# A change to a kernel

A Trainium2 kernel in raw Bass for eight cores. Each change is traced through the code before it is run; then its result is given, and at the end why.

## The inputs

From the reference program:

~~~python
D_MODEL = 1024
BATCH = 8
SEQ = 2048
DEPTH = 1
EPS = 1e-6
MLA_HEADS = 8
MLA_NOPE = 64
MLA_ROPE = 32
MLA_VDIM = 64
MLA_Q_RANK = 384
MLA_KV_RANK = 256
MLA_QK = MLA_NOPE + MLA_ROPE
MLA_WIDTH = MLA_HEADS * MLA_VDIM
ROPE_THETA = 10000.0
Q_BLOCK = 128
GLA_HEADS = 4
GLA_DK = D_MODEL // 2
GLA_DV = D_MODEL
GLA_HK = GLA_DK // GLA_HEADS
GLA_HV = GLA_DV // GLA_HEADS
GLA_GATE_RANK = 16
GLA_GATE_NORM = 16.0
GLA_CHUNK = 64
SPLITS = (MLA_Q_RANK, MLA_KV_RANK, MLA_ROPE, MLA_WIDTH,
          GLA_DK, GLA_DK, GLA_DV, GLA_GATE_RANK, GLA_DV,
          D_MODEL, D_MODEL)
D_IN = sum(SPLITS)
def setup_inputs(seed: int = 0) -> dict:
    key = jax.random.key(seed)
    ks = jax.random.split(key, 20)
    def w(k, shape, fan_in):
        return jax.random.normal(k, shape, jnp.float32) * fan_in ** -0.5
    def gain(k, shape):
        return 1.0 + 0.02 * jax.random.normal(k, shape, jnp.float32)
    x = jax.random.normal(ks[0], (BATCH, SEQ, D_MODEL), jnp.float32)
    positions = (jnp.arange(SEQ, dtype=jnp.int32)[None, :]
                 + jax.random.randint(ks[1], (BATCH, 1), 0, 64, dtype=jnp.int32))
    return {
        'x': x,
        'positions': positions,
        'g_in': gain(ks[2], (DEPTH, D_MODEL)),
        'w_in': w(ks[3], (DEPTH, D_MODEL, D_IN), D_MODEL),
        'g_q': gain(ks[4], (DEPTH, MLA_Q_RANK)),
        'w_uq': w(ks[5], (DEPTH, MLA_Q_RANK, MLA_HEADS * MLA_QK), MLA_Q_RANK),
        'g_kv': gain(ks[6], (DEPTH, MLA_KV_RANK)),
        'w_ukv': w(ks[7], (DEPTH, MLA_KV_RANK, MLA_HEADS * (MLA_NOPE + MLA_VDIM)), MLA_KV_RANK),
        'w_gla_gate': w(ks[8], (DEPTH, GLA_GATE_RANK, GLA_DK), GLA_GATE_RANK),
        'b_gla_gate': 0.01 * jax.random.normal(ks[9], (DEPTH, GLA_DK), jnp.float32),
        'g_gla': gain(ks[10], (DEPTH, GLA_HV)),
        'w_proj_mla': w(ks[11], (DEPTH, MLA_WIDTH, D_MODEL), MLA_WIDTH),
        'w_proj_gla': w(ks[12], (DEPTH, GLA_DV, D_MODEL), GLA_DV),
        'w_out': w(ks[13], (DEPTH, D_MODEL, D_MODEL), D_MODEL),
        'g_final': gain(ks[14], (D_MODEL,)),
    }
~~~

## The kernel

This version passes the check below. Parts that the changes do not touch are left out, as marked.

~~~python
import math
import numpy as np
import concourse.bass as bass
import concourse.mybir as mybir
from concourse.bass_utils import run_bass_kernel_spmd
F32 = mybir.dt.float32
BF16 = mybir.dt.bfloat16
I32 = mybir.dt.int32
AF = mybir.ActivationFunctionType
ALU = mybir.AluOpType
DSZ = {F32: 4, BF16: 2, I32: 4}
S = 2048
D = 1024
NT = 16
NC4 = 4
EPS = 1e-6
DIN = 6320
# ... lines 18 to 23 stand in the diff
TWO_PI = 2 * math.pi
C1 = 6.28125
C2 = TWO_PI - C1
class Arena:
# ... lines 28 to 31 left out
        self.views = {F32: self.t}
    def at(self, off, dtype, n):
        sz = DSZ[dtype]
        assert off % 4 == 0 and off + n * sz <= self.nbytes, ("SBUF arena overflow", off, n * sz, self.nbytes)
# ... lines 36 to 42 stand in the diff
class Banks:
    def __init__(self, nc):
        self.full = [nc.alloc_semaphore(f"bank{b}_full") for b in range(8)]
        self.drained = [nc.alloc_semaphore(f"bank{b}_drained") for b in range(8)]
        self.n_full = [0] * 8
        self.n_drained = [0] * 8
        self.of = {}
    def take(self, key, b, drains=1, fills=1):
        before = self.n_drained[b]
        self.n_full[b] += fills
        self.n_drained[b] += drains
        self.of[key] = (b, self.n_full[b], before, self.n_drained[b])
class Engine:
# ... lines 56 to 58 left out
    def wait_ge(self, sem, value):
        if value > self.seen.get(sem.name, 0):
            self.seen[sem.name] = value
            self.e.wait_ge(sem, value)
BLOCKS = ("qg", "kg", "vg0", "vg1", "zg0", "zg1", "zm", "wpm", "gm0", "gm1", "pg0", "gg0", "pg1", "gg1", "wo0", "wo1")
def r3(ap, a):
    return ap.rearrange("p (a b) -> p a b", a=a)
def k3(dram2d):
    return dram2d.rearrange("(kc p) n -> p kc n", p=128)
PIECES = {"lat": 8, "sm": 8, "X1": 3, "X2": 3, "q": 3, "k": 2, "v": 4, "qg": 8, "kg": 8}
def group(key):
# ... lines 70 to 100 stand in the diff
    out = []
    fill, done, cost, total = [], 0, 0.0, 1.0
    def weight(u):
        p, c, hh, k = units[u]
        return 0.6 + 0.6 if k == 2 * c + 1 else 1.0
    ends = [v for v, (p, c, hh, k) in enumerate(units) if k == 2 * c + 1]
    for u in range(len(units) + 5):
        if u < len(units):
            if u % UNITS == 0:
# ... lines 110 to 116 stand in the diff
                        groups += [("q", p + 1, c), mine.pop(0), ("k", p + 1, c), ("v", p + 1, c)]
                groups += mine
                out += fill[done:]
                fill, done, cost = [f for g in groups for f in group(g)], 0, 0.0
# ... lines 121 to 146 left out
def order_gla():
    zg = [("zg", m, c) for c in range(NC4) for m in range(8)]
    zm = [("zm", m, c) for m in range(4) for c in range(NC4)]
    groups = zg + zm
# ... lines 151 to 166 left out
    return out + groups[done:]
def order_merge():
    return [(which, m, c) for which in ("ym", "yg") for m in range(8) for c in range(NC4)]
def build_program():
    nc = bass.Bass("TRN2", target_bir_lowering=False)
# ... lines 172 to 179 stand in the diff
    wblk_d = din("w_blocks", [len(BLOCKS) * 128, 4096])
    gq_d = din("g_q", [128, 3])
    wuq_d = din("w_uq", [128, 3 * 768])
    gkv_d = din("g_kv", [128, 2])
    wukv_d = din("w_ukv", [128, 2 * 1024])
# ... lines 185 to 189 left out
    A = Arena(nc, 212736)
    psum = nc.alloc_psum_tensor("psum", [128, 4096], F32)
    psum_b = psum.bitcast(BF16)
    B = Banks(nc)
    def bank(i):
        return psum[:, i * 512:(i + 1) * 512]
    def bank2(i):
        return r3(psum[:, i * 512:(i + 2) * 512], 2)
    def bank_b(i):
        return psum_b[:, i * 1024:(i + 1) * 1024]
    hT = r3(A.tile(BF16, 8 * S), 8)
    slots = [A.tile(BF16, 4096) for _ in range(4)]
    off_oT = (A.top + 63) // 64 * 64
    oT = r3(A.tile(BF16, 4 * S), 4)
    junk = A.tile(BF16, D)
    ident_b = A.tile(BF16, 128)
    ident_f = A.tile(F32, 128)
    ones_b = A.tile(BF16, 128)
    maskb = A.tile(BF16, 128)
    mask01 = A.tile(BF16, 128)
    eps_t = A.tile(F32, 1)
    half_t = A.tile(F32, 1)
# ... lines 212 to 217 stand in the diff
    nbg_t = A.tile(F32, 4)
    dec = r3(A.tile(F32, 4 * NT), 4)
    posi = A.tile(I32, NT)
    posf = A.tile(F32, NT)
    freqrow = A.tile(F32, 16)
    st0 = A.tile(F32, 3 * NT)
# ... lines 224 to 226 left out
    o_Q, o_V, o_PT, o_rc, o_K = 0, 16384, 28672, 34816, 38912
    o_cq, o_ckv, o_QR, o_wuq, o_wukv, o_qg, o_kg, o_end = 55296, 67584, 75776, 83968, 88576, 92672, 109056, 125440
    assert base + o_end <= A.nbytes, (base + o_end, A.nbytes)
    def at(off, dtype, n):
        return A.at(base + off, dtype, n)
    Qall = r3(at(o_Q, BF16, 4 * S), 4)
    alr = at(o_Q, F32, S)[96:128, :]
    wga = at(o_Q + 8192, F32, 512)[96:128, :]
    V = [r3(at(o_V + 6144 * i, BF16, NT * 192), NT) for i in range(2)]
    PT = [r3(at(o_PT + 2048 * i, BF16, 1024), 2) for i in range(NPT)]
    rc = [at(o_rc + 2048 * i, F32, 512) for i in range(2)]
    Kall = r3(at(o_K, BF16, 4 * S), 4)
    cqT = r3(at(o_cq, BF16, 3 * S), 3)
    ckvT = r3(at(o_ckv, BF16, 2 * S), 2)
    QR = [at(o_QR + 4096 * i, BF16, S) for i in range(2)]
    wuq = r3(at(o_wuq, BF16, 3 * 768), 3)
    wukv = r3(at(o_wukv, BF16, 2 * 1024), 2)
    qgT = r3(at(o_qg, BF16, 4 * S), 4)
# ... lines 245 to 260 stand in the diff
    gC = [at(o_K + 8192 + 2048 * i, F32, 512) for i in range(2)]
    rmask = at(o_K + 12288, F32, 512)
    kstt = [r3(at(o_K + 14336 + 512 * i, BF16, 256), 2) for i in range(2)]
    junk2 = [at(o_K + 15360 + 512 * i, BF16, 256) for i in range(2)]
    zu = [at(o_K + 1024 * i, BF16, 512) for i in range(3)]
# ... lines 266 to 282 left out
    FRONT, ATTN, GATES, GLA, MERGE = order_front(), order_attention(), order_gates(), order_gla(), order_merge()
# ... lines 284 to 288 left out
    def block_of(u):
        p, c, hh, k = UN[u]
        return (p * NC4 + c) * 2 + hh
    def block_ends(u):
# ... lines 293 to 312 stand in the diff
        elif st[0] == "PV" and block_ends(st[1]):
            n = block_of(st[1])
            B.take(("O", n), 6 + n % 2, fills=0)
    evac = {}
    for st in GATES:
# ... lines 318 to 323 left out
    for st in GLA:
        if st[0] in ("zg", "zm"):
# ... lines 326 to 337 left out
    for n, st in enumerate(MERGE):
# ... lines 339 to 341 left out
        for hf in range(2):
            B.take(("f", t, hf), 4 + hf + 2 * (t % 2))
    sem = nc.alloc_semaphore
    d_cq = [sem(f"d_cq{j}") for j in range(3)]
    d_ckv, d_sm = sem("d_ckv"), sem("d_sm")
    d_slot = [sem(f"d_slot{i}") for i in range(5)]
    d_wuq, d_wukv = sem("d_wuq"), sem("d_wukv")
    n_loads = [0] * 5
    W = {}
    def load(name, slot, after, kcn=8):
# ... lines 352 to 365 left out
    load("gg0", 0, ("zm", 3, 3))
    load("pg1", 1, ("y", "ym", 7, 3))
    load("gg1", 2, ("g", "ym", 3, 3))
    wcq = [r3(slots[0][:, 1024 * j:1024 * (j + 1)], 8) for j in range(3)]
# ... lines 370 to 378 stand in the diff
    v_kr1, v_kr, v_qr = sem("v_kr1"), sem("v_kr"), sem("v_qr")
    d_k0 = [sem(f"d_k0_{c}") for c in range(NC4)]
    d_q0 = [sem(f"d_q0_{c}") for c in range(NC4)]
    d_k1 = sem("d_k1")
    d_q = [None] + [sem(f"d_q{p}") for p in range(1, 4)]
    p_pv, a_rln, a_rc = sem("p_pv"), sem("a_rln"), sem("a_rc")
    d_wga, d_gla = sem("d_wga"), sem("d_gla")
    a_gexp, a_gln, v_scan, a_dec, a_gB, a_gC = (
        sem("a_gexp"), sem("a_gln"), sem("v_scan"), sem("a_dec"), sem("a_gB"), sem("a_gC"))
    v_qmul, v_kmul = sem("v_qmul"), sem("v_kmul")
    v_kst, a_sbf, a_oss, g_oms, g_ors = sem("v_kst"), sem("a_sbf"), sem("a_oss"), sem("g_oms"), sem("g_ors")
    v_zm, g_wg, v_yu, v_mT = sem("v_zm"), sem("g_wg"), sem("v_yu"), sem("v_mT")
    d_gfin = sem("d_gfin")
    d_wout = [sem("d_wout0"), sem("d_wout1")]
    d_xf = [sem(f"d_xf{i}") for i in range(NXB)]
    a_fss, a_fln, a_frs, v_oo = sem("a_fss"), sem("a_fln"), sem("a_frs"), sem("v_oo")
    d_out = [sem("d_out0"), sem("d_out1")]
    def full(key):
        b, n, _, _ = B.of[key]
        return B.full[b], n
    def drained(key):
        b, _, _, after = B.of[key]
        return B.drained[b], after
    LAST_O = [("O", 30), ("O", 31)]
    LAST_OT = ("ot", 2 * NT - 1)
# ... lines 404 to 439 stand in the diff
        engine.dma_start(out=ggl_t, in_=ggla_d).then_inc(d_gla, 16)
        for p in range(1, 4):
            if p >= 2:
                e.wait_ge(p_pv, UNITS * (p - 1))
            for h in range(2 * p, 2 * p + 2):
                for hf in range(2):
                    engine.dma_start(out=Qall[64 + 16 * hf:80 + 16 * hf, h % 4, :], in_=QR[hf][16 * h:16 * h + 16, :]).then_inc(d_q[p], 16)
        e.wait_ge(*drained(LAST_OT))
        engine.dma_start(out=gfin_bc, in_=gfin_d.to_broadcast([128, D])).then_inc(d_gfin, 16)
        for t in range(NXB):
            engine.dma_start(out=xf[t], in_=x_d[t * 128:(t + 1) * 128, :]).then_inc(d_xf[t], 16)
        for t in range(NT):
            e.wait_ge(v_oo, t + 1)
            if t == NT - 1:
                engine.dma_start(out=out_d[t * 128:(t + 1) * 128, 0:512], in_=oout[t % 2][:, 0:512]).then_inc(d_out[t % 2], 16)
                e.wait_ge(v_oo, t + 2)
                engine.dma_start(out=out_d[t * 128:(t + 1) * 128, 512:D], in_=oout[t % 2][:, 512:D]).then_inc(d_out[t % 2], 16)
# ... lines 457 to 459 left out
            if u < NT:
                engine.dma_start(out=xf[u % NXB], in_=x_d[u * 128:(u + 1) * 128, :]).then_inc(d_xf[u % NXB], 16)
        for k in range(2):
            e.wait_ge(d_out[k], 16 * (NT // 2 + k))
    def pool_program(engine):
        e = Engine(engine)
        TT = engine.tensor_tensor
        def load_slot(name):
            slot, _, _, dst, src, after = W[name]
            if after is not None:
                e.wait_ge(*full(after))
            engine.dma_start(out=dst, in_=src).then_inc(d_slot[slot], 16)
        engine.iota(iota_i, [[1, 128]], base=0, channel_multiplier=-1).then_inc(g_const, 1)
        for j in range(16):
            fj = float(np.float32(10000.0) ** np.float32(-j / 16.0))
            engine.memset(freqrow[:, j:j + 1], fj).then_inc(g_const, 1)
        for j in range(3):
# ... lines 477 to 505 stand in the diff
            e.wait_ge(*drained(("lat", 3, j)))
# ... lines 507 to 514 stand in the diff
        e.wait_ge(d_gla, 32)
        engine.tensor_scalar(out=nbg_t, in0=nbg_t, scalar1=-1.0, scalar2=None, op0=ALU.mult).then_inc(g_gcon, 1)
        load_slot("zg0")
        load_slot("zg1")
# ... lines 519 to 521 left out
        engine.memset(r3(rmask, 4)[:, :, 0:1], 0.0).then_inc(g_gcon, 1)
        load_slot("zm")
        load_slot("wpm")
        for u in range(2 * NT):
            ss = ss4[u % 2]
# ... lines 527 to 529 left out
            engine.tensor_scalar(out=ss[:, 2:4], in0=ss[:, 0:2], scalar1=1.0 / 256, scalar2=EPS, op0=ALU.mult, op1=ALU.add).then_inc(g_oms, 1)
            e.wait_ge(g_oms, u + 1)
            TT(out=ss[:, 4:6], in0=ss[:, 2:4], in1=mhalf[:, 0:2], op=ALU.pow).then_inc(g_ors, 1)
        load_slot("gm1")
        e.wait_ge(*drained(LAST_OT))
        load_slot("pg0")
        load_slot("gg0")
        def gains(name):
            slot, n, w = W[name][0:3]
            e.wait_ge(d_slot[slot], 16 * n)
            for par in range(2):
                half = w.rearrange("p (k two) n -> p k two n", two=2)[:, :, par, :]
                engine.tensor_scalar(out=half, in0=half, scalar1=ggl_t[:, par:par + 1], scalar2=None, op0=ALU.mult).then_inc(g_wg, 1)
        gains("pg0")
        e.wait_ge(v_zm, 16)
        for hf in range(2):
            i = BLOCKS.index(("wo0", "wo1")[hf])
            engine.dma_start(out=woutb[:, hf, :], in_=wblk_d[i * 128:(i + 1) * 128, :]).then_inc(d_wout[hf], 16)
# ... lines 548 to 550 left out
    def pe_program(engine):
        e = Engine(engine)
        def bank_free(key):
            b, _, before, _ = B.of[key]
            e.wait_ge(B.drained[b], before)
            return b
        def evacuated(key):
            e.wait_ge(*drained(key))
        def weights(name):
            slot, n, w = W[name][0:3]
            e.wait_ge(d_slot[slot], 16 * n)
# ... lines 562 to 570 stand in the diff
                c = key[1]
                sl = slice(c * 512, (c + 1) * 512)
                if kind == "sm":
                    e.wait_ge(d_sm, 16)
                    w = wsm[:, k, :]
                elif key[2] < 3:
                    e.wait_ge(d_cq[key[2]], 16)
                    w = wcq[key[2]][:, k, :]
# ... lines 579 to 585 stand in the diff
                c = key[1]
                c0 = 512 if kind == "X1" else 640
                e.wait_ge(v_w, 3)
# ... lines 589 to 592 left out
            elif kind == "q":
                _, p, c = key
# ... lines 595 to 599 left out
            elif kind == "k":
                _, p, c = key
# ... lines 602 to 606 left out
            elif kind == "v":
                _, p, c = key
# ... lines 609 to 616 left out
            else:
                _, l, c = key
# ... lines 619 to 624 left out
        for st in FRONT:
            if st[0] == "rtr":
                _, g, idx = st
                e.wait_ge(v_const, 2)
                e.wait_ge(a_sin, 2 * (g // 2) + idx + 1)
                b = bank_free(st)
                for k in range(4):
# ... lines 632 to 651 stand in the diff
                mm = engine.matmul(bank(b), lhsT=ones_b, rhs=sq[n_ones % 4], start=(j in (0, 3)), stop=(j in (2, 4)))
                n_ones += 1
                mm.then_inc(B.full[b] if j in (2, 4) else p_ones, 1)
        for st in ATTN:
            if st[0] == "S":
                u = st[1]
                p, c, hh, k2 = UN[u]
# ... lines 659 to 666 stand in the diff
                else:
                    e.wait_ge(d_q[p], 64)
                for m in range(2):
# ... lines 670 to 699 left out
        for st in GATES:
            if st[0] == "vg":
                _, t, hp = st
# ... lines 703 to 713 left out
        for st in GLA:
# ... lines 715 to 767 left out
        for st in MERGE:
            which, m, c = st
            sl = slice(c * 512, (c + 1) * 512)
# ... lines 771 to 789 left out
        for t in range(NT):
            e.wait_ge(v_mT, 28 + t // 4 + 1)
            for hf in range(2):
                e.wait_ge(d_wout[hf], 16)
# ... lines 794 to 797 left out
    def act_program(engine):
        e = Engine(engine)
        def filled(key):
            e.wait_ge(*full(key))
            return B.of[key][0]
# ... lines 803 to 816 stand in the diff
                for idx in range(2):
# ... lines 818 to 830 stand in the diff
                        e.wait_ge(*full(("norm", cc, jj)))
                    else:
# ... lines 833 to 856 stand in the diff
                dst = V[0][:, 4 * c:4 * c + 4, :].rearrange("p t (s e) -> p t s e", s=3)[:, :, 0:3:2, :]
                engine.activation(out=dst, in_=bank(b).rearrange("p (t s e) -> p t s e", t=4, s=2), func=AF.Copy).then_inc(B.drained[b], 1)
        for st in ATTN:
            if st[0] == "S":
# ... lines 861 to 868 left out
                engine.activation(out=PT[u % NPT][:, :, n0:512], in_=bank2(b)[:, :, n0:512], func=AF.Exp, scale=SCALE).then_inc(B.drained[b], 1)
# ... lines 870 to 887 left out
        for st in GATES:
            if st[0] == "vg" and evac[st] == "act":
                _, t, hp = st
                b = filled(st)
                engine.activation(out=vg[:, t, hp * 512:(hp + 1) * 512], in_=bank(b), func=AF.Copy).then_inc(B.drained[b], 1)
            elif st[0] == "gexp":
                _, c, l = st
# ... lines 895 to 916 left out
        for st in GLA:
# ... lines 918 to 950 left out
        for n, st in enumerate(MERGE):
# ... lines 952 to 973 left out
    def dve_program(engine):
        e = Engine(engine)
        def filled(key):
            e.wait_ge(*full(key))
            return B.of[key][0]
        def evacuated(key):
            e.wait_ge(*drained(key))
        TT, TS, STT, CP = engine.tensor_tensor, engine.tensor_scalar, engine.scalar_tensor_tensor, engine.tensor_copy
# ... lines 982 to 984 left out
        CP(out=ident_b, in_=ident_f).then_inc(v_const, 1)
# ... lines 986 to 989 left out
        CP(out=posf, in_=posi).then_inc(v_ang, 1)
        e.wait_ge(v_ang, 1)
        TT(out=r3(ang[0][:, 0:256], NT), in0=posf.unsqueeze(2).to_broadcast([128, NT, 16]), in1=freqrow.unsqueeze(1).to_broadcast([128, NT, 16]), op=ALU.mult).then_inc(v_ang, 1)
# ... lines 993 to 997 left out
        CP(out=ang[3], in_=ang_i[2]).then_inc(v_ang, 1)
        e.wait_ge(v_ang, 5)
        STT(out=ang[1], in0=ang[3], scalar=-C1, in1=ang[0], op0=ALU.mult, op1=ALU.add).then_inc(v_ang, 1)
        e.wait_ge(v_ang, 6)
        STT(out=ang[0], in0=ang[3], scalar=-C2, in1=ang[1], op0=ALU.mult, op1=ALU.add).then_inc(v_ang, 1)
# ... lines 1003 to 1006 left out
        TT(out=ang[1], in0=ang[0], in1=ang[2], op=ALU.add).then_inc(v_ang, 1)
        e.wait_ge(v_ang, 9)
        TT(out=ang[0], in0=ang[1], in1=ang[3], op=ALU.add).then_inc(v_ang, 1)
        e.wait_ge(v_ang, 10)
        TS(out=ang[1], in0=ang[0], scalar1=math.pi, scalar2=-math.pi, op0=ALU.min, op1=ALU.max).then_inc(v_ang, 1)
        def piece_done(key):
            kind = key[0]
            if kind == "X2":
                c = key[1]
                sl = slice(c * 512, (c + 1) * 512)
                for idx in range(2):
                    evacuated(("rtr", c, idx))
                if c > 0:
                    e.wait_ge(v_qr, 2 * c)
                b = filled(("X1", c))
                TT(out=ropet[0], in0=bank(b), in1=cosT[:, sl], op=ALU.mult)
                TT(out=ropet[3], in0=bank(b), in1=sinT[:, sl], op=ALU.mult).then_inc(B.drained[b], 1)
                b = filled(("X2", c))
                TT(out=ropet[1], in0=bank(b), in1=sinT[:, sl], op=ALU.mult)
                TT(out=ropet[2], in0=bank(b), in1=cosT[:, sl], op=ALU.mult).then_inc(B.drained[b], 1)
                evacuated(("X1", c))
                evacuated(("X2", c))
                TT(out=QR[0][:, sl], in0=ropet[0], in1=ropet[1], op=ALU.subtract).then_inc(v_qr, 1)
                TT(out=QR[1][:, sl], in0=ropet[2], in1=ropet[3], op=ALU.add).then_inc(v_qr, 1)
            elif kind in ("q", "k"):
                _, p, c = key
                sl = slice(c * 512, (c + 1) * 512)
                if p >= 2:
                    e.wait_ge(p_pv, UNITS * (p - 1))
                dst = Qall if kind == "q" else Kall
                i = 2 * (p % 2)
                b = filled(key)
                CP(out=dst[0:64, i, sl], in_=bank(b)[0:64, :])
                CP(out=dst[0:64, i + 1, sl], in_=bank(b)[64:128, :]).then_inc(B.drained[b], 1)
            elif kind == "v":
                _, p, c = key
                e.wait_ge(g_vones, 1 + p % 2)
                if p >= 2:
                    e.wait_ge(p_pv, UNITS * (p - 1))
                b = filled(key)
                dst = V[p % 2][:, 4 * c:4 * c + 4, :].rearrange("p t (s e) -> p t s e", s=3)[:, :, 0:3:2, :]
                CP(out=dst, in_=bank(b).rearrange("p (t s e) -> p t s e", t=4, s=2)).then_inc(B.drained[b], 1)
            elif kind in ("qg", "kg"):
                _, l, c = key
                b = filled(key)
                dst = qgT if kind == "qg" else kgT
                CP(out=dst[:, l, c * 512:(c + 1) * 512], in_=bank(b)).then_inc(B.drained[b], 1)
        for st in FRONT:
            if st[0] == "rtr":
# ... lines 1056 to 1104 stand in the diff
                p, c, hh, k2 = UN[ENDS[n_o]]
                vlo, slo = (0, 64) if hh == 0 else (64, 0)
                b = B.of["O", n_o][0]
                e.wait_ge(a_rc, n_o + 1)
                TT(out=oT[vlo:vlo + 64, p, c * 512:(c + 1) * 512], in0=bank(b)[vlo:vlo + 64, :], in1=rc[n_o % 2][slo:slo + 64, :], op=ALU.mult).then_inc(B.drained[b], 1)
# ... lines 1110 to 1112 left out
        for st in GATES:
            if st[0] == "vg" and evac[st] == "dve":
                _, t, hp = st
                b = filled(st)
                CP(out=vg[:, t, hp * 512:(hp + 1) * 512], in_=bank(b)).then_inc(B.drained[b], 1)
            elif st[0] == "scan":
                _, c, l = st
                j = 4 * c + l
                e.wait_ge(a_gln, j + 1)
                engine.tensor_tensor_scan(out=gA[j % 2], data0=rmask, data1=gB[j % 2], initial=0.0, op0=ALU.mult, op1=ALU.add).then_inc(v_scan, 1)
            elif st[0] == "gmul":
                _, c, l = st
                j = 4 * c + l
                sl = slice(c * 512, (c + 1) * 512)
# ... lines 1127 to 1133 left out
        for st in GLA:
            if st[0] == "zm":
                _, m, c = st
                evacuated(st)
                sl = oT[:, m, c * 512:(c + 1) * 512]
# ... lines 1139 to 1186 left out
        for n, st in enumerate(MERGE):
# ... lines 1188 to 1221 left out
def kernel(x, positions, g_in, w_in, g_q, w_uq, g_kv, w_ukv, w_gla_gate, b_gla_gate,
# ... lines 1223 to 1226 left out
    w_in = f(w_in).reshape(D, DIN)
    w_small = np.zeros((D, 128), np.float32)
# ... lines 1229 to 1233 left out
    wuq = f(w_uq).reshape(384, 8, 96)
    wuq = np.concatenate([wuq[:, :, 0:64].reshape(384, 512), wuq[:, :, 64:80].reshape(384, 128), wuq[:, :, 80:96].reshape(384, 128)], axis=1)
    wukv = f(w_ukv).reshape(256, 8, 2, 64).transpose(0, 2, 1, 3).reshape(256, 1024)
    wpm, wpg, wo = f(w_proj_mla).reshape(512, D), f(w_proj_gla).reshape(D, D), f(w_out).reshape(D, D)
    def rows(w):
        k, n = w.shape
        return np.ascontiguousarray(w.reshape(k // 128, 128, n).transpose(1, 0, 2).reshape(128, k // 128 * n))
    wide = lambda c0: w_in[:, c0:c0 + 512]
    blocks = {"qg": wide(C_QG), "kg": wide(C_KG), "vg0": wide(C_VG), "vg1": wide(C_VG + 512), "zg0": wide(C_ZG), "zg1": wide(C_ZG + 512),
              "zm": wide(C_ZM), "wpm": wpm, "gm0": wide(C_GM), "gm1": wide(C_GM + 512), "pg0": wpg[:, 0:512], "pg1": wpg[:, 512:1024],
# ... lines 1244 to 1250 stand in the diff
        "g_kv": col(g_kv, 2), "w_ukv": rows(wukv),
        "w_gla_gate": f(w_gla_gate).reshape(16, 512), "b_gla_gate": col(b_gla_gate, 4),
        "g_gla": col(g_gla, 2),
        "g_final": f(g_final).reshape(1, D),
    }
    if "nc" not in _NC_CACHE:
        _NC_CACHE["nc"] = build_program()
    nc = _NC_CACHE["nc"]
    in_maps = []
# ... lines 1260 to 1265 stand in the diff
    _NC_CACHE["last"] = res
    return np.stack([np.asarray(r["out"], dtype=np.float32) for r in res.results], axis=0)
~~~

## The check

Each version is built for the chip and then run in the instruction-level simulator with its race detector on. The run must end, and the outputs must be finite and agree with the reference within bounds. A version can fail by a data race, a semaphore race, a deadlock, NaN or inf, wrong values, a read of memory that it has not written, or a refusal by the build. The simulator fills memory that was never written with NaN and refuses most reads of bytes that still belong to an earlier tile.

## Change 1, to the kernel above

~~~diff
--- before.py
+++ after.py
@@ -18,6 +18,7 @@
 C_CQ, C_CKV, C_KR, C_ZM, C_QG, C_KG, C_VG, C_ALR, C_ZG, C_GM, C_GG = (
     0, 384, 640, 672, 1184, 1696, 2208, 3232, 3248, 4272, 5296)
 NXB = 4
+NXS = 6
 NPT = 3
 UNITS = 40
 SCALE = 96.0 ** -0.5
@@ -36,7 +37,8 @@
         if dtype not in self.views:
             self.views[dtype] = self.t.bitcast(dtype)
         return self.views[dtype][:, off // sz: off // sz + n]
-    def tile(self, dtype, n, align=64):
+    def tile(self, dtype, n):
+        align = 64 if n * DSZ[dtype] >= 64 else 16
         off = (self.top + align - 1) // align * align
         self.top = off + n * DSZ[dtype]
         return self.at(off, dtype, n)
@@ -70,31 +72,37 @@
     n = PIECES[key[0]]
     return [("F", key, k) for k in range(n)]
 def order_front():
-    def quarters(c):
-        q0 = group(("lat", c, 0))
-        if c > 0:
-            q0 += group(("k", 0, c - 1)) + group(("v", 0, c - 1))
-        q0 += group(("lat", c, 1)) + [("ones", c, 0)]
-        q1 = group(("lat", c, 2)) + [("ones", c, 1)] + group(("lat", c, 3))
-        q2 = [("ones", c, 2)] + group(("lat", c, 4)) + [("ones", c, 3)] + group(("sm", c)) + [("ones", c, 4)]
-        q3 = group(("q", 0, c)) + group(("X1", c)) + group(("X2", c)) if c < 3 else []
-        return [q0, q1, q2, q3]
-    beside = {0: [("sin", 1)], 1: [("rtr", 0, 0), ("rtr", 0, 1)],
-              2: [("rtr", 1, 0), ("rtr", 1, 1), ("rtr", 2, 0), ("rtr", 2, 1)], 3: [("rtr", 3, 0), ("rtr", 3, 1)]}
-    out = [("xs", 0), ("xn", 0), ("xs", 1), ("sin", 0)]
-    for t in range(NT):
-        if t + 1 < NT:
-            out.append(("xn", t + 1))
-        out += [("xt", t), ("xc", t)]
-        out += quarters(t // 4 - 1)[t % 4] if t >= 4 else beside[t]
-        if t + 2 < NT:
-            out.append(("xs", t + 2))
-    for part in quarters(3):
-        out += part
+    out = [("xs", t) for t in range(4)] + [("sin", 0), ("sin", 1)]
+    for c in range(NC4):
+        q, k, v, x1, x2, sm = ("q", 0, c - 1), ("k", 0, c - 1), ("v", 0, c - 1), ("X1", c - 1), ("X2", c - 1), ("sm", c)
+        first = 0 < c < 3
+        xs = [("xs", t) for t in range(4 * c + 4, 4 * c + 8) if t < NT]
+        out += [("rs", c), ("diag", c), ("rsb", c)]
+        for kc in range(8):
+            out += [("h", c, kc)] + [("F", ("lat", c, j), kc) for j in range(3)]
+            if c == 0 and kc % 2 == 1:
+                out += [("rtr", kc // 2, 0), ("rtr", kc // 2, 1)]
+        if first:
+            out += group(x1) + group(x2) + [("rope", c - 1)]
+        out += [("sq", c, 0), ("sq", c, 1), ("sq", c, 2), ("ones", c, 0), ("ones", c, 1)]
+        for kc in range(8):
+            out += [("F", ("lat", c, j), kc) for j in (3, 4)]
+            if kc == 1:
+                out.append(("ones", c, 2))
+        out += xs[0:1] + [("norm", c, 2), ("nlat", c, 2)] + group(sm) + [("kr", c)]
+        out += xs[1:3]
+        if first:
+            out += group(q) + [("ev", q)]
+        out += [("sq", c, 3), ("sq", c, 4)] + xs[3:4]
+        if first:
+            out += group(k) + [("ev", k)]
+        out += [("ones", c, 3), ("ones", c, 4), ("norm", c, 4), ("nlat", c, 4), ("alr", c)]
+        if first:
+            out += group(v) + [("ev", v)]
     return out
 def attention_units():
     return [(p, c, hh, k) for p in range(4) for c in range(NC4) for hh in range(2) for k in range(2 * c + 2)]
-N_QKG = (6, 7, 7, 12)
+N_QKG = (5, 7, 8, 12)
 def order_attention():
     units = attention_units()
     qkg = [(w, l, c) for c in range(NC4) for l in range(4) for w in ("qg", "kg")]
@@ -110,7 +118,8 @@
                 p = u // UNITS
                 groups = []
                 if p == 0:
-                    groups += [("X1", 3), ("X2", 3), ("q", 0, 3), ("k", 0, 3), ("v", 0, 3)]
+                    for c in range(2, NC4):
+                        groups += [("X1", c), ("X2", c), ("q", 0, c), ("k", 0, c), ("v", 0, c)]
                 mine = [qkg.pop(0) for _ in range(N_QKG[p])]
                 if p + 1 < 4:
                     for c in range(NC4):
@@ -172,8 +181,9 @@
     def din(name, shape, dt=F32):
         return nc.dram_tensor(name, shape, dt, kind="ExternalInput").ap()
     x_d = din("x", [S, D])
+    xT_d = din("x_by_channel", [NC4 * 128, 8 * 512])
     pos_d = din("pos", [128, NT], I32)
-    gin_d = din("g_in", [1, D])
+    gin_d = din("g_in", [128, 8])
     wcq_d = din("w_cq", [128, 3 * 1024])
     wckv_d = din("w_ckv", [128, 8 * 256])
     wsm_d = din("w_small", [128, 8 * 128])
@@ -212,6 +222,8 @@
     mhalf = A.tile(F32, 2)
     lnq_t = A.tile(F32, 1)
     sign_t = A.tile(F32, 1)
+    ones_f = A.tile(F32, 128)
+    gin_t = A.tile(F32, 8)
     gq_t = A.tile(F32, 3)
     gkv_t = A.tile(F32, 2)
     ggl_t = A.tile(F32, 2)
@@ -245,16 +257,16 @@
     kgT = r3(at(o_kg, BF16, 4 * S), 4)
     cosT = A.at(off_oT, F32, S)
     sinT = A.at(off_oT + 8192, F32, S)
-    rep = [at(o_Q + 8192, F32, S), at(o_K + 8192, F32, S)]
     ang = [at(o_QR + 2048 * i, F32, 512) for i in range(4)]
     ang_i = [at(o_QR + 2048 * i, I32, 512) for i in range(4)]
     sq = [at(o_V + 6144 + 1024 * i, BF16, 512) for i in range(4)]
     rtmp = [at(o_V + 10240 + 2048 * i, F32, 512) for i in range(4)]
     krope = at(o_rc, BF16, S)
+    diag = at(o_kg + 8192, F32, 512)
     krt = [slots[i].bitcast(F32)[:, 1536:2048] for i in range(2)]
-    xs = [at(o_qg + 4096 * i, F32, D) for i in range(NXB)]
-    xn = [at(o_kg + 2048 * i, BF16, D) for i in range(2)]
-    gin_bc = at(o_kg + 4096, F32, D)
+    rep = [at(o_qg, F32, S), at(o_qg + 8192, F32, S)]
+    xs = [at(off, F32, D) for off in (o_kg, o_kg + 4096, o_Q + 8192, o_Q + 12288, o_K + 8192, o_K + 12288)]
+    xT = [r3(A.at(32768 + 2 * 8192, F32, 4096), 8), r3(at(o_qg, F32, 4096), 8)]
     ropet = [at(o_kg + 8192 + 2048 * i, F32, 512) for i in range(4)]
     gA = [at(o_K + 2048 * i, F32, 512) for i in range(2)]
     gB = [at(o_K + 4096 + 2048 * i, F32, 512) for i in range(2)]
@@ -293,20 +305,24 @@
         p, c, hh, k = UN[u]
         return k == 2 * c + 1
     n_misc = 0
+    IN_FRONT = [st[1] for st in FRONT if st[0] == "F" and st[2] == 0]
     for st in FRONT + ATTN:
-        if st[0] == "xt":
-            B.take(st, 2)
-        elif st[0] == "rtr":
-            B.take(st, n_misc % 2)
-            n_misc += 1
+        if st[0] == "rtr":
+            B.take(st, (1, 5, 6, 7)[(2 * st[1] + st[2]) % 4])
+        elif st[0] == "rsb":
+            B.take(st, 0)
         elif st[0] == "ones" and st[2] in (0, 3):
-            B.take(("norm",) + (st[1], (2, 4)[st[2] // 3]), n_misc % 2)
-            n_misc += 1
+            B.take(("norm",) + (st[1], (2, 4)[st[2] // 3]), st[2] // 3)
         elif st[0] == "F" and st[2] == 0:
-            if st[1][0] == "lat":
-                B.take(st[1], 3 + st[1][2])
+            key = st[1]
+            if key[0] == "lat":
+                B.take(key, (2, 3, 4, 6, 7)[key[2]])
+            elif key[0] == "sm":
+                B.take(key, 5, drains=2)
+            elif key in IN_FRONT:
+                B.take(key, {"X1": 5, "X2": 1, "q": 1, "k": 0, "v": 5}[key[0]])
             else:
-                B.take(st[1], n_misc % 2)
+                B.take(key, n_misc % 2)
                 n_misc += 1
         elif st[0] == "S":
             B.take(st, 2 + 2 * (st[1] % 2))
@@ -370,9 +386,10 @@
     wckv = r3(slots[1][:, 0:2048], 8)
     wsm = r3(slots[1][:, 2048:3072], 8)
     g_const, v_const, g_vones, g_gcon = sem("g_const"), sem("v_const"), sem("g_vones"), sem("g_gcon")
-    d_xs = [sem(f"d_xs{i}") for i in range(NXB)]
-    d_gin, d_pos, d_small = sem("d_gin"), sem("d_pos"), sem("d_small")
-    a_xss, g_xms, g_xrs, v_xn = sem("a_xss"), sem("g_xms"), sem("g_xrs"), sem("v_xn")
+    d_xs = [sem(f"d_xs{i}") for i in range(NXS)]
+    d_xT = [[sem(f"d_xT{i}_{k}") for k in range(4)] for i in range(2)]
+    d_pos, d_small = sem("d_pos"), sem("d_small")
+    a_xss, g_xms, g_xrs, v_diag, v_h = sem("a_xss"), sem("g_xms"), sem("g_xrs"), sem("v_diag"), sem("v_h")
     v_ang, a_sin = sem("v_ang"), sem("a_sin")
     a_sq, p_ones, a_lln, a_lrs = sem("a_sq"), sem("p_ones"), sem("a_lln"), sem("a_lrs")
     v_w = sem("v_w")
@@ -404,36 +421,47 @@
     def sp_program(engine):
         e = Engine(engine)
         def load_x(t):
-            engine.dma_start(out=xs[t % NXB], in_=x_d[t * 128:(t + 1) * 128, :]).then_inc(d_xs[t % NXB], 16)
+            if t >= NXS:
+                e.wait_ge(a_xss, t - NXS + 1)
+            engine.dma_start(out=xs[t % NXS], in_=x_d[t * 128:(t + 1) * 128, :]).then_inc(d_xs[t % NXS], 16)
+        def load_xT(c):
+            if c >= 2:
+                e.wait_ge(*drained(("rsb", c - 2)))
+            elif c == 1:
+                for idx in range(2):
+                    e.wait_ge(*full(("rtr", 3, idx)))
+            for k in range(4):
+                engine.dma_start(out=xT[c % 2][:, 2 * k:2 * k + 2, :], in_=r3(xT_d[c * 128:(c + 1) * 128, k * 1024:(k + 1) * 1024], 2)).then_inc(d_xT[c % 2][k], 16)
         engine.dma_start(out=posi, in_=pos_d).then_inc(d_pos, 16)
-        load_x(0)
-        engine.dma_start(out=gin_bc, in_=gin_d.to_broadcast([128, D])).then_inc(d_gin, 16)
-        for t in range(1, NXB):
+        for t in range(4):
             load_x(t)
+        engine.dma_start(out=gin_t, in_=gin_d).then_inc(d_small, 16)
         engine.dma_start(out=gq_t, in_=gq_d).then_inc(d_small, 16)
         engine.dma_start(out=gkv_t, in_=gkv_d).then_inc(d_small, 16)
-        for t in range(NXB, NT):
-            e.wait_ge(v_xn, t - NXB + 1)
-            load_x(t)
+        load_xT(0)
+        for c in range(1, NC4):
+            for t in range(4 * c, 4 * c + 4):
+                load_x(t)
+            load_xT(c)
         for c in range(NC4):
             sl = slice(c * 512, (c + 1) * 512)
             e.wait_ge(v_kr, c + 1)
             for hf in range(2):
                 engine.dma_start(out=Kall[64 + 16 * hf:80 + 16 * hf, 0:2, sl], in_=krope[32 * hf:32 * hf + 16, sl].unsqueeze(1).to_broadcast([16, 2, 512])).then_inc(d_k0[c], 16)
-            if c < 3:
+            if c < 2:
                 e.wait_ge(v_qr, 2 * c + 2)
                 for h in range(2):
                     for hf in range(2):
                         engine.dma_start(out=Qall[64 + 16 * hf:80 + 16 * hf, h, sl], in_=QR[hf][16 * h:16 * h + 16, sl]).then_inc(d_q0[c], 16)
-        e.wait_ge(*full(("rtr", 3, 0)))
-        e.wait_ge(*full(("rtr", 3, 1)))
+        e.wait_ge(a_xss, NT)
         for hf in range(2):
             engine.dma_start(out=Kall[64 + 16 * hf:80 + 16 * hf, 2:4, :], in_=krope[32 * hf:32 * hf + 16, :].unsqueeze(1).to_broadcast([16, 2, S])).then_inc(d_k1, 16)
-        e.wait_ge(v_qr, 8)
-        sl = slice(3 * 512, 4 * 512)
-        for h in range(2):
-            for hf in range(2):
-                engine.dma_start(out=Qall[64 + 16 * hf:80 + 16 * hf, h, sl], in_=QR[hf][16 * h:16 * h + 16, sl]).then_inc(d_q0[3], 16)
+        for c in range(2, NC4):
+            e.wait_ge(v_qr, 2 * c + 2)
+            sl = slice(c * 512, (c + 1) * 512)
+            for h in range(2):
+                for hf in range(2):
+                    engine.dma_start(out=Qall[64 + 16 * hf:80 + 16 * hf, h, sl], in_=QR[hf][16 * h:16 * h + 16, sl]).then_inc(d_q0[c], 16)
         e.wait_ge(g_gcon, 1)
         engine.dma_start(out=wga[16:32, :], in_=wgg_d).then_inc(d_wga, 16)
         engine.dma_start(out=nbg_t, in_=bgg_d).then_inc(d_gla, 16)
@@ -477,29 +505,29 @@
             engine.dma_start(out=slots[0][:, 1024 * j:1024 * (j + 1)], in_=wcq_d[:, 1024 * j:1024 * (j + 1)]).then_inc(d_cq[j], 16)
         engine.memset(eps_t, EPS).then_inc(g_const, 1)
         engine.memset(ones_b, 1.0).then_inc(g_const, 1)
+        engine.memset(ones_f, 1.0).then_inc(g_const, 1)
         engine.memset(mhalf, -0.5).then_inc(g_const, 1)
         engine.memset(lnq_t, math.log(128.0 ** -0.5)).then_inc(g_const, 1)
         engine.memset(sign_t, 1.0).then_inc(g_const, 1)
-        e.wait_ge(g_const, 22)
+        e.wait_ge(g_const, 23)
         engine.memset(sign_t[0:16, :], -1.0).then_inc(g_const, 1)
         engine.memset(V[0][:, :, 64:128], 1.0).then_inc(g_vones, 1)
+        engine.dma_start(out=slots[1][:, 0:2048], in_=wckv_d).then_inc(d_ckv, 16)
+        engine.dma_start(out=slots[1][:, 2048:3072], in_=wsm_d).then_inc(d_sm, 16)
         for st in FRONT:
-            if st == ("xt", 0):
-                engine.dma_start(out=slots[1][:, 0:2048], in_=wckv_d).then_inc(d_ckv, 16)
-                engine.dma_start(out=slots[1][:, 2048:3072], in_=wsm_d).then_inc(d_sm, 16)
-            elif st == ("xt", 2):
-                engine.dma_start(out=wuq, in_=r3(wuq_d, 3)).then_inc(d_wuq, 16)
-                engine.dma_start(out=wukv, in_=r3(wukv_d, 2)).then_inc(d_wukv, 16)
-            elif st == ("xt", 11):
-                load_slot("qg")
-                load_slot("kg")
-            elif st[0] == "xs":
-                t = st[1]
-                ss, ms, rs = (st0[:, 3 * t + k:3 * t + k + 1] for k in range(3))
-                e.wait_ge(a_xss, t + 1)
+            if st[0] == "rs":
+                c = st[1]
+                ss, ms, rs = (st0[:, NT * k + 4 * c:NT * k + 4 * c + 4] for k in range(3))
+                e.wait_ge(a_xss, 4 * c + 4)
                 engine.tensor_scalar(out=ms, in0=ss, scalar1=1.0 / D, scalar2=EPS, op0=ALU.mult, op1=ALU.add).then_inc(g_xms, 1)
-                e.wait_ge(g_xms, t + 1)
-                TT(out=rs, in0=ms, in1=mhalf[:, 0:1], op=ALU.pow).then_inc(g_xrs, 1)
+                e.wait_ge(g_xms, c + 1)
+                TT(out=rs, in0=ms, in1=mhalf[:, 0:1].to_broadcast([128, 4]), op=ALU.pow).then_inc(g_xrs, 1)
+                if c == 0:
+                    engine.dma_start(out=wuq, in_=r3(wuq_d, 3)).then_inc(d_wuq, 16)
+                    engine.dma_start(out=wukv, in_=r3(wukv_d, 2)).then_inc(d_wukv, 16)
+        e.wait_ge(*drained(("rsb", 2)))
+        load_slot("qg")
+        load_slot("kg")
         e.wait_ge(v_kr, 4)
         e.wait_ge(*full(("norm", 3, 4)))
         for j in range(5):
@@ -507,8 +535,7 @@
         engine.memset(V[1][:, :, 64:128], 1.0).then_inc(g_vones, 1)
         load_slot("vg0")
         load_slot("vg1")
-        e.wait_ge(*full(("rtr", 3, 0)))
-        e.wait_ge(*full(("rtr", 3, 1)))
+        e.wait_ge(a_xss, NT)
         e.wait_ge(g_vones, 2)
         engine.memset(wga, 0.0).then_inc(g_gcon, 1)
         e.wait_ge(g_gcon, 1)
@@ -562,9 +589,11 @@
             return w
         def last_of(key, mm):
             mm.then_inc(full(key)[0], 1)
-        def hT_ready(c):
-            for t in range(4 * c, 4 * c + 4):
-                evacuated(("xt", t))
+        def h_ready(c, kc):
+            if kc < 7:
+                e.wait_ge(v_h, 7 * c + kc + 1)
+            else:
+                evacuated(("rsb", c))
         def piece(key, k):
             kind = key[0]
             if kind in ("lat", "sm"):
@@ -579,7 +608,7 @@
                 else:
                     e.wait_ge(d_ckv, 16)
                     w = wckv[:, k, (key[2] - 3) * 128:(key[2] - 2) * 128]
-                hT_ready(c)
+                h_ready(c, k)
                 b = bank_free(key)
                 mm = engine.matmul(bank(b), lhsT=w, rhs=hT[:, k, sl], start=(k == 0), stop=(k == 7))
             elif kind in ("X1", "X2"):
@@ -632,20 +661,18 @@
                     t = 4 * g + k
                     mm = engine.transpose(out=bank(b)[:, k * 128:(k + 1) * 128], in_=rep[idx][:, t * 128:(t + 1) * 128], identity=ident_f)
                 last_of(st, mm)
-            elif st[0] == "xt":
-                t = st[1]
-                e.wait_ge(v_xn, t + 1)
+            elif st[0] == "rsb":
+                e.wait_ge(g_const, 24)
+                e.wait_ge(v_diag, st[1] + 1)
                 b = bank_free(st)
-                for kc in range(8):
-                    mm = engine.transpose(out=bank_b(b)[:, kc * 128:(kc + 1) * 128], in_=xn[t % 2][:, kc * 128:(kc + 1) * 128], identity=ident_b)
-                last_of(st, mm)
+                last_of(st, engine.matmul(bank(b), lhsT=ones_f, rhs=diag, start=True, stop=True))
             elif st[0] == "F":
                 piece(st[1], st[2])
             elif st[0] == "ones":
                 _, c, j = st
                 fin = ("norm", c, 2 if j < 3 else 4)
                 b = B.of[fin][0]
-                e.wait_ge(g_const, 23)
+                e.wait_ge(g_const, 24)
                 e.wait_ge(a_sq, 5 * c + j + 1)
                 if j in (0, 3):
                     bank_free(fin)
@@ -659,8 +686,7 @@
                 i = (2 * p + hh) % 4
                 b = bank_free(st)
                 if u < 2:
-                    for j in range(3):
-                        evacuated(("lat", 3, j))
+                    evacuated((("lat", 3, 1), ("sm", 3))[u])
                 evacuated(("q", p, c))
                 if p == 0:
                     e.wait_ge(d_q0[c], 64)
@@ -803,14 +829,14 @@
         def evacuated(key):
             e.wait_ge(*drained(key))
         e.wait_ge(v_const, 4)
-        e.wait_ge(g_const, 23)
+        e.wait_ge(g_const, 24)
         n_sq = 0
         for st in FRONT:
             if st[0] == "xs":
                 t = st[1]
-                e.wait_ge(d_xs[t % NXB], 16 * (t // NXB + 1))
+                e.wait_ge(d_xs[t % NXS], 16 * (t // NXS + 1))
                 e.wait_ge(a_xss, t)
-                engine.activation(out=junk, in_=xs[t % NXB], func=AF.Square, accum_out=st0[:, 3 * t:3 * t + 1]).then_inc(a_xss, 1)
+                engine.activation(out=junk, in_=xs[t % NXS], func=AF.Square, accum_out=st0[:, t:t + 1]).then_inc(a_xss, 1)
             elif st[0] == "sin":
                 e.wait_ge(v_ang, 11)
                 half = st[1]
@@ -818,13 +844,9 @@
                     src = r3(ang[1][:, idx * 256 + half * 128:idx * 256 + half * 128 + 128], 8).unsqueeze(2).to_broadcast([128, 8, 8, 16])
                     dst = rep[idx][:, half * 1024:(half + 1) * 1024].rearrange("p (t h f) -> p t h f", t=8, h=8)
                     engine.activation(out=dst, in_=src, func=AF.Sin).then_inc(a_sin, 1)
-            elif st[0] == "xc":
-                t = st[1]
-                b = filled(("xt", t))
-                engine.activation(out=hT[:, :, t * 128:(t + 1) * 128], in_=r3(bank_b(b), 8), func=AF.Copy).then_inc(B.drained[b], 1)
-            elif st[0] == "F" and st[1][0] == "lat" and st[2] == 7:
-                _, c, j = st[1]
-                b = filled(st[1])
+            elif st[0] == "sq":
+                _, c, j = st
+                b = filled(("lat", c, j))
                 if n_sq >= 4:
                     cc, jj = divmod(n_sq - 4, 5)
                     if jj in (2, 4):
@@ -833,24 +855,28 @@
                         e.wait_ge(p_ones, 3 * cc + (0, 1, 1, 2, 2)[jj] + 1)
                 engine.activation(out=sq[n_sq % 4], in_=bank(b), func=AF.Square).then_inc(a_sq, 1)
                 n_sq += 1
-            elif st[0] == "ones" and st[2] in (2, 4):
+            elif st[0] == "norm":
                 _, c, j = st
-                b = filled(("norm", c, j))
+                b = filled(st)
                 i = 0 if j == 2 else 2
                 engine.activation(out=rtmp[i], in_=bank(b), func=AF.Ln, scale=1.0 / (384.0 if j == 2 else 256.0), bias=eps_t).then_inc(B.drained[b], 1)
-                evacuated(("norm", c, j))
+                evacuated(st)
                 if c > 0:
                     for jj in range(3) if j == 2 else range(3, 5):
                         evacuated(("lat", c - 1, jj))
                 engine.activation(out=rtmp[i + 1], in_=rtmp[i], func=AF.Exp, scale=-0.5).then_inc(a_lrs, 1)
-            elif st[0] == "F" and st[1][0] == "q" and st[2] == 2:
-                _, p, c = st[1]
+            elif st[0] == "alr":
+                c = st[1]
+                b = filled(("sm", c))
+                engine.activation(out=alr[:, c * 512:(c + 1) * 512], in_=bank(b)[0:32, :], func=AF.Copy).then_inc(B.drained[b], 1)
+            elif st[0] == "ev" and st[1][0] in ("q", "k"):
+                kind, p, c = st[1]
                 sl = slice(c * 512, (c + 1) * 512)
                 b = filled(st[1])
                 for h in range(2):
-                    op = engine.activation(out=Qall[0:64, h, sl], in_=bank(b)[64 * h:64 * h + 64, :], func=AF.Copy)
+                    op = engine.activation(out=(Qall if kind == "q" else Kall)[0:64, h, sl], in_=bank(b)[64 * h:64 * h + 64, :], func=AF.Copy)
                 op.then_inc(B.drained[b], 1)
-            elif st[0] == "F" and st[1][0] == "v" and st[2] == 3:
+            elif st[0] == "ev":
                 _, p, c = st[1]
                 e.wait_ge(g_vones, 1)
                 b = filled(st[1])
@@ -1056,49 +1082,51 @@
                 _, g, idx = st
                 b = filled(st)
                 CP(out=(sinT, cosT)[idx][:, g * 512:(g + 1) * 512], in_=bank(b)).then_inc(B.drained[b], 1)
-            elif st[0] == "xn":
-                t = st[1]
-                rs = st0[:, 3 * t + 2:3 * t + 3]
-                e.wait_ge(d_gin, 16)
-                e.wait_ge(g_xrs, t + 1)
-                if t >= 2:
-                    filled(("xt", t - 2))
-                STT(out=xn[t % 2], in0=xs[t % NXB], scalar=rs, in1=gin_bc, op0=ALU.mult, op1=ALU.mult).then_inc(v_xn, 1)
-            elif st[0] == "ones" and st[2] in (2, 4):
+            elif st[0] == "diag":
+                c = st[1]
+                e.wait_ge(g_xrs, c + 1)
+                if c >= 2:
+                    e.wait_ge(v_qr, 2 * c - 2)
+                elif c == 1:
+                    filled(("rsb", 0))
+                rs = st0[:, 2 * NT + 4 * c:2 * NT + 4 * c + 4]
+                TT(out=r3(diag, 4), in0=ident_f.unsqueeze(1).to_broadcast([128, 4, 128]), in1=rs.unsqueeze(2).to_broadcast([128, 4, 128]), op=ALU.mult).then_inc(v_diag, 1)
+            elif st[0] == "h":
+                _, c, kc = st
+                e.wait_ge(d_small, 48)
+                e.wait_ge(d_xT[c % 2][kc // 2], 16 * (c // 2 + 1))
+                b = filled(("rsb", c))
+                op = STT(out=hT[:, kc, c * 512:(c + 1) * 512], in0=xT[c % 2][:, kc, :], scalar=gin_t[:, kc:kc + 1], in1=bank(b), op0=ALU.mult, op1=ALU.mult)
+                op.then_inc(v_h if kc < 7 else B.drained[b], 1)
+            elif st[0] == "nlat":
                 _, c, j = st
-                if (c, j) == (0, 2):
-                    e.wait_ge(d_small, 32)
+                e.wait_ge(a_lrs, 2 * c + (1 if j == 2 else 2))
+                for jj in range(3) if j == 2 else range(3, 5):
+                    dst = (cqT[:, jj, :] if jj < 3 else ckvT[:, jj - 3, :])[:, c * 512:(c + 1) * 512]
+                    b = filled(("lat", c, jj))
+                    TT(out=dst, in0=bank(b), in1=rtmp[1 if j == 2 else 3], op=ALU.mult).then_inc(B.drained[b], 1)
+                if (c, j) == (0, 4):
                     e.wait_ge(d_wuq, 16)
                     for k in range(3):
                         TS(out=wuq[:, k, :], in0=wuq[:, k, :], scalar1=gq_t[:, k:k + 1], scalar2=None, op0=ALU.mult).then_inc(v_w, 1)
                     e.wait_ge(d_wukv, 16)
                     for k in range(2):
                         TS(out=wukv[:, k, :], in0=wukv[:, k, :], scalar1=gkv_t[:, k:k + 1], scalar2=None, op0=ALU.mult).then_inc(v_w, 1)
-                e.wait_ge(a_lrs, 2 * c + (1 if j == 2 else 2))
-                for jj in range(3) if j == 2 else range(3, 5):
-                    dst = (cqT[:, jj, :] if jj < 3 else ckvT[:, jj - 3, :])[:, c * 512:(c + 1) * 512]
-                    b = filled(("lat", c, jj))
-                    TT(out=dst, in0=bank(b), in1=rtmp[1 if j == 2 else 3], op=ALU.mult).then_inc(B.drained[b], 1)
-            elif st[0] == "F" and st[2] == PIECES[st[1][0]] - 1:
-                key = st[1]
-                if key[0] in ("lat", "q", "v"):
-                    pass
-                elif key[0] == "sm":
-                    c = key[1]
-                    sl = slice(c * 512, (c + 1) * 512)
-                    b = filled(key)
-                    if c > 0:
-                        e.wait_ge(v_kr, c)
-                    for idx in range(2):
-                        evacuated(("rtr", c, idx))
-                    CP(out=alr[:, sl], in_=bank(b)[0:32, :])
-                    TT(out=krt[0][0:48, :], in0=bank(b)[0:48, :], in1=cosT[0:48, sl], op=ALU.mult).then_inc(v_kr1, 1)
-                    TT(out=krt[1][0:48, :], in0=bank(b)[64:112, :], in1=sinT[64:112, sl], op=ALU.mult).then_inc(B.drained[b], 1)
-                    e.wait_ge(v_kr1, c + 1)
-                    evacuated(key)
-                    STT(out=krope[0:48, sl], in0=krt[1][0:48, :], scalar=sign_t[0:48, :], in1=krt[0][0:48, :], op0=ALU.mult, op1=ALU.add).then_inc(v_kr, 1)
-                else:
-                    piece_done(key)
+            elif st[0] == "kr":
+                c = st[1]
+                sl = slice(c * 512, (c + 1) * 512)
+                b = filled(("sm", c))
+                if c > 0:
+                    e.wait_ge(v_kr, c)
+                for idx in range(2):
+                    evacuated(("rtr", c, idx))
+                TT(out=krt[0][0:48, :], in0=bank(b)[0:48, :], in1=cosT[0:48, sl], op=ALU.mult).then_inc(v_kr1, 1)
+                TT(out=krt[1][0:48, :], in0=bank(b)[64:112, :], in1=sinT[64:112, sl], op=ALU.mult).then_inc(B.drained[b], 1)
+                e.wait_ge(v_kr1, c + 1)
+                evacuated(("sm", c))
+                STT(out=krope[0:48, sl], in0=krt[1][0:48, :], scalar=sign_t[0:48, :], in1=krt[0][0:48, :], op0=ALU.mult, op1=ALU.add).then_inc(v_kr, 1)
+            elif st[0] == "rope":
+                piece_done(("X2", st[1]))
         for st in ATTN:
             if st[0] == "scale":
                 n_o = st[1]
@@ -1244,7 +1272,7 @@
               "gg0": wide(C_GG), "gg1": wide(C_GG + 512), "wo0": wo[:, 0:512], "wo1": wo[:, 512:1024]}
     col = lambda a, k: np.ascontiguousarray(f(a).reshape(k, 128).T)
     shared = {
-        "g_in": f(g_in).reshape(1, D), "w_small": rows(w_small), "w_ckv": rows(w_in[:, C_CKV:C_CKV + 256]),
+        "g_in": col(g_in, 8), "w_small": rows(w_small), "w_ckv": rows(w_in[:, C_CKV:C_CKV + 256]),
         "w_cq": np.concatenate([rows(w_in[:, C_CQ + 128 * j:C_CQ + 128 * (j + 1)]) for j in range(3)], axis=1),
         "w_blocks": np.concatenate([rows(blocks[name]) for name in BLOCKS], axis=0),
         "g_q": col(g_q, 3), "w_uq": rows(wuq),
@@ -1260,6 +1288,7 @@
     for b in range(8):
         m = dict(shared)
         m["x"] = x[b]
+        m["x_by_channel"] = np.ascontiguousarray(x[b].reshape(NC4, 512, 8, 128).transpose(0, 3, 2, 1).reshape(NC4 * 128, 8 * 512))
         m["pos"] = np.ascontiguousarray(positions[b].reshape(NT, 128).T)
         in_maps.append(m)
     res = run_bass_kernel_spmd(nc, in_maps, core_ids=list(range(8)))
~~~

### Trace

1. The diff in order.
 - `NXS = 6`; small tiles are aligned to 16 bytes.
 - `order_front` is rebuilt around `rs`, `diag`, `rsb`, `h`, `sq`, `norm`, `nlat`, `kr`, `alr`, `ev`, `rope`. X/q/k/v of chunk 2 move into ATTN, and `N_QKG` becomes (5, 7, 8, 12).
 - New input `x_by_channel`; `g_in` becomes [128, 8]. New tiles `ones_f`, `gin_t`.
 - `rep`, `xs`, `diag`, `xT` are placed anew. PSUM banks are reassigned; `sm` has drains=2.
 - New semaphores `d_xT`, `v_diag`, `v_h`. SP, Pool, PE, ACT and DVE follow the new order; `g_const` ends at 24, `d_small` at 48.

2. Arithmetic of the new h. `x_by_channel` is reshaped to [c, tok, kc, p] and transposed to [c, p, kc, tok], so `xT[p, kc, tok]` holds channel 128·kc+p. `col(g_in, 8)` gives the same [p, kc]. `diag` holds ident·rs in four blocks; ones_f^T @ diag puts rs[token] on all 128 partitions in 512 fp32, one bank. The `h` STT reads one PSUM tensor, one SBUF tensor and a [128,1] scalar, within the PSUM page's limit of one PSUM tensor input for VectorE. The values agree with xn·g_in.

3. Constants and counts. Pool increments: iota 1, freqrow 16, then eps, ones_b, ones_f, mhalf, lnq, sign = 23, then `sign_t[0:16]` = 24. The inner wait is 23 and the consumers wait for 24. If an unprinted DVE wait is lower, `sign_t` is still ordered, because DVE waits on `rsb` and PE waited for 24 first. `d_small` gets gin, gq, gkv: 48, which `h` awaits before `gin_t` and before the later gq/gkv scaling.

4. Space. Through st0: hT 32768, slots to 65536, oT to 81920, junk and the bf16/fp32 constants to 85504; eps and half at 85504 and 85520, mhalf, lnq, sign to 85572; ones_f 85632–86144; gin to 86176, gq/gkv/ggl/nbg to 86240; dec 86272–86528; posi, posf, freqrow to 86720; st0 to 86912. The limit on base is 212736−125440 = 87296, leaving 384 bytes for lines 224–226, which are not printed. By the old packing st0 ended at 86720. The growth is 192 bytes, and small tiles in those lines shrink, so no refusal follows.

5. `xT` buffers. `xT[0]` is bytes 49152–65536, slots 2 and 3. Could `load_slot("qg")` overwrite it? Pool waits `drained(("rsb", 2))`, incremented by h(2,7), the last read of that buffer. The old code loaded qg and kg while slots 0 and 1 still held latent weights, so these are the other slots. `xT[1]` covers both `rep` halves; `load_xT(1)` waits for full of rtr(3,0) and (3,1), and MATMULs complete in program order on TensorE by its page. Reloads for c=2, 3 wait for rsb(0), rsb(1) drained. Each quarter has its own semaphore, awaited at 16 and then 32, so no two loads in flight share one.

6. `xs`, six slots. Load t waits `a_xss >= t-5`: t=6 needs 1, t=15 needs 10. The slots cover kgT's first half and Qall/Kall planes 2–3. ACT writes only planes 0–1 in the front. SP writes to Kall planes 2–3 come after `e.wait_ge(a_xss, NT)`, and Pool's `wga` memset likewise. DVE writes q(1), k(1), kg after diag(3), which needed rs(3) and so a_xss 16. Nothing overwrites a live row.

7. `diag` shares bytes with `ropet[0]`. diag(1) waits rsb(0) full. diag(2) needs v_qr 2, diag(3) v_qr 4, from rope(0) and rope(1). A rope follows the h steps of its chunk, each of which waited for `rsb` full, so PE has read diag by then. kg at l=2 would hit `ropet`; five groups in p=0 end at qg(2,0), so it comes after rope(3).

8. SP for a deadlock: x0–3, xT0, x4–7, xT1 (rtr 3, chunk 0), x8–11, xT2 (rsb 0), x12–15, xT3 (rsb 1). ACT consumes x12 only in chunk 2. No wait points at a later chunk. d_q0[2] and [3] now wait on ropes inside ATTN; by then SP owes nothing else that PE needs first.

9. Banks in the front. Bank 0: rsb, norm2, k. Bank 1: rtr, X2, q, norm4. Bank 5: rtr, sm, X1, v. Lat: 2, 3, 4, 6, 7. PE's order matches the takes. For c=1: X1 waits both sm(0) drains (ACT `alr`, DVE second krt TT); q waits rope; norm4 waits ev q; v waits sm(1) drained, and ACT runs alr before `ev v`. The sq ring: sq(1,3) waits ones(0,4), sq(1,4) waits ones(1,0), already issued. No cycle. Two engines increment drained[5] for sm, but every waiter asks for the sum, so the order between them is immaterial.

10. ATTN chunk 2. S at u=12 needs q(0,2). Twelve of 40 units pass first, while X1, X2, q, k, v of chunk 2 are the first 15 of 106 pieces (30+40+36). A pro-rata spread issues about 32 by then, and 30 pieces are due by u=24 against about 64. The pacing lines are left out; this margin is ample. The quotas sum to 32, and p=0 pops four of five.

11. S banks. u=0 uses 2 and 3: `bank_free` covers lat(3,0), the new wait lat(3,1). u=1 uses 4 and 5: lat(3,2) by bank_free, sm(3) by the new wait. Bank 5's last front user is sm(3), since v and X1 stop at chunk 2.

12. The weakened PE wait has a second side. PT[0] begins at o_V+12288, exactly rtmp[1], which nlat(3,2) reads for lat(3,2). Does S(0) still wait for that read? PE now waits only for lat(3,0) and (3,1), so exp(0) on ACT could write PT[0] while DVE reads rtmp[1]. ACT first runs sq(3,3), sq(3,4) and norm(3,4), two activations, behind the same a_lrs, but that is timing and not an order. ACT lines 861–868 before the exp are left out. PT[2] equally covers rtmp[3], read for lat(3,4); the old PE wait named only j=0..2, so it never guarded that pair, and the passing version needs a guard elsewhere, most naturally on ACT. No failure is shown, though this is the weakest place.

13. `alr` moved from DVE to ACT, out at partitions 96–127 from PSUM 0–31, 32 lanes from aligned starts. Its GATES reader on PE is covered by sm(3), awaited before S(1) with both drains counted.

14. Forecast: layout, counts, banks and the queue orders all close. The riskiest new access is exp(0) on PT[0] over rtmp[1]; the printed lines leave its guard to the omitted ACT lines, and a race there would be the first failure. The riskiest one that closes in print is xT[1] over `rep`, by the wait on full rtr(3, idx). A pass is the likelier result.

Verdict before the run: it passes the check (chance of passing: 69 in 100).

### Result

The version failed with a data race.

~~~text
PsumBankConflict: PSUM bank conflict (core 0): Activation READ(psum) and the earlier DVE READ(psum) both use PSUM bank 5, partitions 0-31, and nothing orders them: the earlier instruction is DVE instruction #37 and engine Activation is only synchronized with DVE instructions through #33.
Prior Instruction I-6460 : DVE TensorTensor out=[dt.float32@arena_set+9728:[[53184, 48], [1, 512]]] in=[dt.float32@psum_set+2560:[[4096, 48], [1, 512]], dt.float32@arena_set+16384:[[53184, 48], [1, 512]]] op=AluOpType.mult  update:S[v_kr1]++1
Current Instruction I-4753 : ACT Activation out=[dt.float32@arena_set+5127408:[[53184, 32], [1, 512]]] in=[dt.float32@psum_set+2560:[[4096, 32], [1, 512]], 0, 1, 0] func=ActivationFunctionType.Copy  update:S[bank5_drained]++1
~~~

## Trying a fix

The message sets the ACT copy into `alr` (psum offset 2560 = bank 5, partitions 0-31) against DVE #37, the multiply into `krt[0]` that reads partitions 0-47 of the same bank and raises `v_kr1`. Both wait only for `full(("sm", 0))`; ACT knows DVE only through #33. The new `alr` step set this off: the old `CP(out=alr...)` was on DVE, in one queue with both multiplies. `drains=2` counts both engines but orders neither, and step 9 called that order immaterial. The PSUM page of the Trainium skill makes even two reads of one bank and quadrant collide. ACT must wait for DVE's reads. The reverse order would hold DVE's reads behind `norm(c, 4)`. The other shared banks in the front, `lat`, are ordered already: `nlat` waits for `a_lrs`, after every `sq` it concerns.

~~~diff
--- before.py
+++ after.py
@@ -869,4 +869,5 @@
                 c = st[1]
                 b = filled(("sm", c))
+                e.wait_ge(B.drained[b], B.of[("sm", c)][3] - 1)
                 engine.activation(out=alr[:, c * 512:(c + 1) * 512], in_=bank(b)[0:32, :], func=AF.Copy).then_inc(B.drained[b], 1)
             elif st[0] == "ev" and st[1][0] in ("q", "k"):
~~~

The total less one includes DVE's drain, raised after both multiplies, and ACT's own drain comes after the wait. No cycle appears: DVE raises it before waiting for the full total, and nothing before `kr(c)` on DVE needs `alr(c)`. `alr(3)` now also follows `nlat(3, 2)`, so exp(0) cannot overwrite `rtmp[1]` early. The remaining risk is a fault hidden behind the first, such as `PT[2]` over `rtmp[3]`, whose guard is likely in left-out lines. Chance of passing: 77 in 100.

The patched version passed the check.

The pass confirms that ordering DVE's reads before ACT's copy closes the race; the race detector also reported nothing on `PT[2]` over `rtmp[3]`, though the pass does not show which lines order that pair, and no chip was used. The patch cures the fault. It gives up ACT's overlap with the second product too, though `v_kr1` at `c + 1` would order the colliding one. "Both wait only for" `full` is false of DVE: its branch has `evacuated(("rtr", c, idx))`. DVE's unchanged `evacuated(("sm", c))` still holds it behind ACT's copy.

## Why change 1 failed

The PSUM page of the Trainium skill gives the deciding rule: ScalarE and VectorE may not access one bank and quadrant at once, reads against reads included; colliding reads mostly return wrong data, and the run ends with status 1004. Before the change, DVE's own queue kept the three reads of the `sm` bank apart. A chip would be harmed if the reads overlap; not run.

The trace in hindsight. Step 9 went wrong. It met the very pair and closed it with "Two engines increment drained[5] for sm, but every waiter asks for the sum, so the order between them is immaterial." That settles when the bank may be refilled, not whether the two readers may run together. Step 13 then checked the moved `alr` copy only for lanes and for its later reader on PE, not against the DVE reads of the same bank.

The printed code was enough: `B.take(key, 5, drains=2)`, `bank(b)[0:32, :]` on ACT, `bank(b)[0:48, :]` on DVE, and no wait in the `alr` branch beyond `filled`.

Step 12's suspicion about `rtmp[1]` under `PT[0]` stays undecided for change 1. The failing run stopped at chunk 0. In the patched version `alr(3)` on ACT waits for DVE's reads in `kr(3)`, which follow `nlat(3, 2)`, so exp(0) is ordered after the read of `rtmp[1]` whatever the left-out lines hold. Step 14 carried that suspicion as the riskiest access, so the weight lay in the wrong place, and its claim that the banks "all close" was false for bank 5.

To carry over. When a change moves one of several PSUM reads to another engine, check that a semaphore orders it with every remaining access to the same bank and quadrant, reads included; a summed drain count protects what waits for the sum, such as the next fill, and does not order the two readers with each other.
